# Expert down-projection weights loaded in two halves, with the hidden columns regrouped so that the first half is usable early

A Trainium2 kernel in raw Bass, reviewed for correctness before it was run.

## The reference

~~~python
import jax, jax.numpy as jnp
from jax import lax
import numpy as np
D_MODEL = 1024
BATCH = 1
SEQ = 256
DEPTH = 1
HEAD_DIM = 64
RWKV_HEADS = 8
RWKV_WIDTH = RWKV_HEADS * HEAD_DIM
DECAY_LORA = 64
AAA_LORA = 64
GATE_LORA = 128
RWKV_PROJ_WIDTH = 3 * RWKV_WIDTH + DECAY_LORA + AAA_LORA + GATE_LORA
GN_EPS = 64e-5
MOBA_HEADS = 8
MOBA_WIDTH = MOBA_HEADS * HEAD_DIM
MOBA_BLOCK = 256
MOBA_TOP_K = 3
MOBA_Q_CHUNK = 64
IN_WIDTH = RWKV_PROJ_WIDTH + 3 * MOBA_WIDTH + 2 * D_MODEL
N_EXPERTS = 32
EXPERT_TOP_K = 4
D_FF = D_MODEL
SWIGLU_LIMIT = 7.0
SWIGLU_ALPHA = 1.702
RMS_EPS = 1e-5
GATE_NEG = -1e30
kernel_name = "hybrid_rwkv7_moba_moe_adaln_block"
def rms_norm(x, g):
    xf = x.astype(jnp.float32)
    y = xf * lax.rsqrt(jnp.mean(xf * xf, axis=-1, keepdims=True) + RMS_EPS)
    return (y * g.astype(jnp.float32)).astype(x.dtype)
def rwkv7_mixer(p, mu, w0, w2, a0, a2, g2, k_k, k_a, r_k, ln_w, ln_b):
    B, T, _ = p.shape
    H, N = RWKV_HEADS, HEAD_DIM
    p_prev = jnp.pad(p, ((0, 0), (1, 0), (0, 0)))[:, :-1]
    ps = p + (p_prev - p) * mu
    cuts = [RWKV_WIDTH, 2 * RWKV_WIDTH, 3 * RWKV_WIDTH,
            3 * RWKV_WIDTH + DECAY_LORA, 3 * RWKV_WIDTH + DECAY_LORA + AAA_LORA]
    r, k, v, xw, xa, xg = jnp.split(ps, cuts, axis=-1)
    w = -jax.nn.softplus(-(w0 + jnp.tanh(xw) @ w2)) - 0.5
    a = jax.nn.sigmoid(a0 + xa @ a2)
    g = jax.nn.sigmoid(xg) @ g2
    f32 = jnp.float32
    kk = (k * k_k).astype(f32).reshape(B, T, H, N)
    kk = kk / jnp.maximum(jnp.sqrt(jnp.sum(kk * kk, axis=-1, keepdims=True)), 1e-12)
    k = k * (1 + (a - 1) * k_a)
    decay = jnp.exp(-jnp.exp(w.astype(f32))).reshape(B, T, H, N)
    r_h = r.astype(f32).reshape(B, T, H, N)
    k_h = k.astype(f32).reshape(B, T, H, N)
    v_h = v.astype(f32).reshape(B, T, H, N)
    a_h = a.astype(f32).reshape(B, T, H, N)
    vec_a = -kk
    vec_b = kk * a_h
    def step(S, inp):
        r_t, w_t, k_t, v_t, a_t, b_t = inp
        sa = jnp.einsum('bhij,bhj->bhi', S, a_t)
        S = S * w_t[:, :, None, :] + sa[..., None] * b_t[:, :, None, :] + v_t[..., None] * k_t[:, :, None, :]
        return S, jnp.einsum('bhij,bhj->bhi', S, r_t)
    xs = tuple(jnp.moveaxis(t, 1, 0) for t in (r_h, decay, k_h, v_h, vec_a, vec_b))
    _, y = lax.scan(step, jnp.zeros((B, H, N, N), f32), xs)
    y = jnp.moveaxis(y, 0, 1)
    mean = jnp.mean(y, axis=-1, keepdims=True)
    var = jnp.mean(jnp.square(y - mean), axis=-1, keepdims=True)
    y = ((y - mean) * lax.rsqrt(var + GN_EPS)).reshape(B, T, H * N)
    y = y * ln_w.astype(f32) + ln_b.astype(f32)
    bonus = jnp.sum(r_h * k_h * r_k.astype(f32), axis=-1, keepdims=True) * v_h
    y = y + bonus.reshape(B, T, H * N)
    return (y * g.astype(f32)).astype(p.dtype)
def moba_attention(q, k, v):
    B, T, H, Dh = q.shape
    BS, QC = MOBA_BLOCK, MOBA_Q_CHUNK
    NB = -(-T // BS)
    Tp = NB * BS
    pad = ((0, 0), (0, Tp - T), (0, 0), (0, 0))
    q, k, v = jnp.pad(q, pad), jnp.pad(k, pad), jnp.pad(v, pad)
    scale = Dh ** -0.5
    k_blk = k.reshape(B, NB, BS, H, Dh).transpose(0, 3, 1, 2, 4)
    v_blk = v.reshape(B, NB, BS, H, Dh).transpose(0, 3, 1, 2, 4)
    n_sel = min(MOBA_TOP_K, NB - 1)
    q_blk_id = jnp.arange(Tp) // BS
    if n_sel > 0:
        k_mean = jnp.mean(k_blk[:, :, :NB - 1].astype(jnp.float32), axis=3)
        gate = jnp.einsum('bthd,bhnd->bhtn', q.astype(jnp.float32), k_mean)
        past = jnp.arange(NB - 1)[None, :] < q_blk_id[:, None]
        gate = jnp.where(past, gate, GATE_NEG)
        _, sel_idx = lax.top_k(gate, n_sel)
    NC = Tp // QC
    q_c = q.reshape(B, NC, QC, H, Dh).transpose(1, 0, 3, 2, 4)
    b_ix = jnp.arange(B)[:, None, None, None]
    h_ix = jnp.arange(H)[None, :, None, None]
    key_off = jnp.arange(BS)
    def chunk(args):
        qc, ci = args
        start = ci * QC
        blk = start // BS
        q_off = start - blk * BS + jnp.arange(QC)
        k_own = lax.dynamic_index_in_dim(k_blk, blk, axis=2, keepdims=False)
        v_own = lax.dynamic_index_in_dim(v_blk, blk, axis=2, keepdims=False)
        s_own = jnp.einsum('bhqd,bhkd->bhqk', qc, k_own).astype(jnp.float32) * scale
        s_own = jnp.where(key_off[None, :] <= q_off[:, None], s_own, -jnp.inf)
        if n_sel == 0:
            p = jax.nn.softmax(s_own, axis=-1).astype(v.dtype)
            return jnp.einsum('bhqk,bhkd->bhqd', p, v_own)
        ic = lax.dynamic_slice_in_dim(sel_idx, start, QC, axis=2)
        k_sel = k_blk[b_ix, h_ix, ic]
        v_sel = v_blk[b_ix, h_ix, ic]
        s_sel = jnp.einsum('bhqd,bhqnkd->bhqnk', qc, k_sel).astype(jnp.float32) * scale
        s_sel = jnp.where((ic < blk)[..., None], s_sel, -jnp.inf)
        s = jnp.concatenate([s_sel.reshape(B, H, QC, n_sel * BS), s_own], axis=-1)
        p = jax.nn.softmax(s, axis=-1).astype(v.dtype)
        p_sel = p[..., :n_sel * BS].reshape(B, H, QC, n_sel, BS)
        p_own = p[..., n_sel * BS:]
        return (jnp.einsum('bhqnk,bhqnkd->bhqd', p_sel, v_sel)
                + jnp.einsum('bhqk,bhkd->bhqd', p_own, v_own))
    out = lax.map(chunk, (q_c, jnp.arange(NC)))
    out = out.transpose(1, 0, 3, 2, 4).reshape(B, Tp, H, Dh)
    return out[:, :T]
def moe_ffn(h, router_w, router_b, w_gate, b_gate, w_up, b_up, w_down, b_down):
    logits = (h @ router_w + router_b).astype(jnp.float32)
    top_v, top_i = lax.top_k(logits, EXPERT_TOP_K)
    top_w = jax.nn.softmax(top_v, axis=-1)
    comb = jnp.sum(jax.nn.one_hot(top_i, N_EXPERTS, dtype=jnp.float32) * top_w[..., None], axis=-2)
    comb = comb.astype(h.dtype)
    y = jnp.zeros_like(h)
    for e in range(N_EXPERTS):
        gt = jnp.minimum(h @ w_gate[e] + b_gate[e], SWIGLU_LIMIT)
        up = jnp.clip(h @ w_up[e] + b_up[e], -SWIGLU_LIMIT, SWIGLU_LIMIT)
        hid = (up + 1) * gt * jax.nn.sigmoid(SWIGLU_ALPHA * gt)
        y = y + comb[..., e:e + 1] * (hid @ w_down[e] + b_down[e])
    return y
def setup_inputs(seed: int = 0) -> dict:
    key = jax.random.key(seed)
    ks = jax.random.split(key, 32)
    D, F, E = D_MODEL, D_FF, N_EXPERTS
    nrm = lambda k, shape, s: jax.random.normal(k, shape, jnp.float32) * s
    return {
        "x": nrm(ks[0], (BATCH, SEQ, D), 1.0),
        "c": nrm(ks[1], (BATCH, D), 1.0),
        "w_ada": nrm(ks[2], (D, 6 * D), D ** -0.5),
        "b_ada": nrm(ks[3], (6 * D,), 0.02),
        "norm1_g": 1.0 + nrm(ks[4], (D,), 0.02),
        "w_in": nrm(ks[5], (D, IN_WIDTH), D ** -0.5),
        "rwkv_mu": jax.random.uniform(ks[6], (RWKV_PROJ_WIDTH,), jnp.float32),
        "rwkv_w0": jax.random.uniform(ks[7], (RWKV_WIDTH,), jnp.float32, -6.0, -1.0),
        "rwkv_w2": nrm(ks[8], (DECAY_LORA, RWKV_WIDTH), 0.1 * DECAY_LORA ** -0.5),
        "rwkv_a0": nrm(ks[9], (RWKV_WIDTH,), 0.5),
        "rwkv_a2": nrm(ks[10], (AAA_LORA, RWKV_WIDTH), 0.1 * AAA_LORA ** -0.5),
        "rwkv_g2": nrm(ks[11], (GATE_LORA, RWKV_WIDTH), GATE_LORA ** -0.5),
        "rwkv_k_k": 0.85 + nrm(ks[12], (RWKV_WIDTH,), 0.02),
        "rwkv_k_a": 1.0 + nrm(ks[13], (RWKV_WIDTH,), 0.02),
        "rwkv_r_k": nrm(ks[14], (RWKV_HEADS, HEAD_DIM), 0.1),
        "rwkv_ln_w": 1.0 + nrm(ks[15], (RWKV_WIDTH,), 0.02),
        "rwkv_ln_b": nrm(ks[16], (RWKV_WIDTH,), 0.02),
        "w_branch_a": nrm(ks[17], (RWKV_WIDTH, D), RWKV_WIDTH ** -0.5),
        "w_branch_b": nrm(ks[18], (MOBA_WIDTH, D), MOBA_WIDTH ** -0.5),
        "w_out": nrm(ks[19], (D, D), D ** -0.5),
        "norm2_g": 1.0 + nrm(ks[20], (D,), 0.02),
        "router_w": nrm(ks[21], (D, E), D ** -0.5),
        "router_b": nrm(ks[22], (E,), 0.01),
        "exp_w_gate": nrm(ks[23], (E, D, F), D ** -0.5),
        "exp_b_gate": nrm(ks[24], (E, F), 0.02),
        "exp_w_up": nrm(ks[25], (E, D, F), D ** -0.5),
        "exp_b_up": nrm(ks[26], (E, F), 0.02),
        "exp_w_down": nrm(ks[27], (E, F, D), F ** -0.5),
        "exp_b_down": nrm(ks[28], (E, D), 0.02),
        "normf_g": 1.0 + nrm(ks[29], (D,), 0.02),
    }
def reference(x, c, w_ada, b_ada, norm1_g, w_in, rwkv_mu, rwkv_w0, rwkv_w2, rwkv_a0, rwkv_a2,
              rwkv_g2, rwkv_k_k, rwkv_k_a, rwkv_r_k, rwkv_ln_w, rwkv_ln_b, w_branch_a, w_branch_b,
              w_out, norm2_g, router_w, router_b, exp_w_gate, exp_b_gate, exp_w_up, exp_b_up,
              exp_w_down, exp_b_down, normf_g):
    B, T, D = x.shape
    mod = (jax.nn.silu(c) @ w_ada + b_ada)[:, None, :]
    shift1, scale1, gate1, shift2, scale2, gate2 = jnp.split(mod, 6, axis=-1)
    cuts = [RWKV_PROJ_WIDTH, RWKV_PROJ_WIDTH + MOBA_WIDTH, RWKV_PROJ_WIDTH + 2 * MOBA_WIDTH,
            RWKV_PROJ_WIDTH + 3 * MOBA_WIDTH, RWKV_PROJ_WIDTH + 3 * MOBA_WIDTH + D]
    for _ in range(DEPTH):
        h = rms_norm(x, norm1_g) * (1 + scale1) + shift1
        proj = h @ w_in
        p_rwkv, q, k, v, g_a, g_b = jnp.split(proj, cuts, axis=-1)
        y_a = rwkv7_mixer(p_rwkv, rwkv_mu, rwkv_w0, rwkv_w2, rwkv_a0, rwkv_a2, rwkv_g2,
                          rwkv_k_k, rwkv_k_a, rwkv_r_k, rwkv_ln_w, rwkv_ln_b) @ w_branch_a
        heads = lambda t: t.reshape(B, T, MOBA_HEADS, HEAD_DIM)
        y_b = moba_attention(heads(q), heads(k), heads(v)).reshape(B, T, MOBA_WIDTH) @ w_branch_b
        mixed = (jax.nn.sigmoid(g_a) * y_a + jax.nn.sigmoid(g_b) * y_b) @ w_out
        x = x + gate1 * mixed
        h2 = rms_norm(x, norm2_g) * (1 + scale2) + shift2
        x = x + gate2 * moe_ffn(h2, router_w, router_b, exp_w_gate, exp_b_gate, exp_w_up,
                                exp_b_up, exp_w_down, exp_b_down)
    return rms_norm(x, normf_g)
_drawn_inputs = setup_inputs
def setup_inputs(seed=0):
    import zlib
    import numpy as np
    out = dict(_drawn_inputs(seed))
    spreads = {}
    factors = {'rwkv_w2': 3.357,
     'rwkv_ln_w': 10.514,
     'rwkv_ln_b': 11.446,
     'router_b': 9.14,
     'exp_b_gate': 8.0,
     'exp_b_up': 21.741,
     'exp_b_down': 8.0,
     'normf_g': 26.751,
     'norm2_g': 4.015}
    for name, (base, spread) in spreads.items():
        noise = np.random.default_rng([zlib.crc32(name.encode()), seed]).standard_normal(out[name].shape)
        drawn = base * np.exp(spread * noise) if base else spread * noise
        out[name] = __import__('jax').numpy.asarray(drawn.astype(out[name].dtype))
    for name, factor in factors.items():
        out[name] = (out[name] * factor).astype(out[name].dtype)
    return out
~~~

## The kernel before

This version passed the check below.

Parts that the change does not touch are left out, as marked.

~~~python
from contextlib import ExitStack, contextmanager
import concourse.bass as bass
from concourse import mybir
F32 = mybir.dt.float32
BF16 = mybir.dt.bfloat16
I32 = mybir.dt.int32
U32 = mybir.dt.uint32
ALU = mybir.AluOpType
ACT = mybir.ActivationFunctionType
AX_X = mybir.AxisListType.X
P = 128
D = 1024
T = 256
TT = T // P
KC = D // P
HD = 64
RH = 8
HP = RH // 2
W = RH * HD
NE = 32
TOPK = 4
SLOTS = 64
PAIRS = NE // 2
MORE = T // SLOTS - 1
MAX_TURNS = T * TOPK // SLOTS
LIMIT = 7.0
ALPHA = 1.702
RMS_EPS = 1e-5
GN_EPS = 64e-5
NEG = -1e30
LAM = 0.6065306597126334
SCALE = HD ** -0.5
MID = HD - 1
VECS = [("c", 8), ("norm1_g", 8), ("rwkv_mu", 14), ("rwkv_w0", 4), ("rwkv_a0", 4), ("rwkv_k_k", 4),
        ("rwkv_k_a", 4), ("rwkv_r_k", 4), ("rwkv_ln_w", 4), ("rwkv_ln_b", 4)]
NVEC = sum(n for _, n in VECS)
LOADS = [("ada", 512 * c, 512) for c in range(4)]
# ... lines 38 to 41 left out
U_WB, U_WA, U_OUT, N_UNITS = (len(LOADS) - _n for _n in (4, 3, 2, 0))
TILES = []
# ... lines 44 to 56 left out
AT_CHUNK = (32, 39)
for _c, _i in enumerate(AT_CHUNK):
    TILES.insert(_i + 1, ("R", None, 0, _c))
AFTER_CHUNKS = AT_CHUNK[1] + 7
WARM_A, WARM_B, WARM_C, WARM_D, WARM_E, WARM_F = 8, 5, 8, 2, 3, 2
AFTER_LORA, AFTER_R, AFTER_Q, AFTER_K, AFTER_V, AFTER_PT, AFTER_PV = 10, 12, 18, 23, 24, 30, 31
BY_VECTOR = ("mod", "yb")
def tile_at(kind, j):
    return [n for n, t in enumerate(TILES) if t[0] == kind and t[3] == j][0]
def reads(i, by_vector=False):
    return sum((t[0] in BY_VECTOR) == by_vector for t in TILES[:i])
def place(h):
    return (h % 2) * HP + h // 2
def level_index(c, k, what, g):
    return c * 34 + (k - 1) * 6 + {"T": 0, "N": 2, "M": 4}[what] + g
def block_kernel(nc, A, out, scratch):
    ctx = ExitStack()
    with ctx:
        def sb(name, n, dt=F32, parts=P):
            return ctx.enter_context(nc.sbuf_tensor(name, [parts, n], dt))
        ring = ctx.enter_context(nc.sbuf_tensor("ring", [P, 4, KC * D], F32))
        PS = ctx.enter_context(nc.psum_tensor("PS", [P, 8, 512], F32))
# ... lines 79 to 100 left out
        PR = PR_t[:, :].rearrange("p (j t) -> p j t", j=14)
        QK_t = sb("QK_t", 8 * T)
        QK = QK_t[:, :].rearrange("p (j t) -> p j t", j=8)
        VM_t = sb("VM_t", TT * 512)
        VM = VM_t[:, :].rearrange("p (a d) -> p a d", a=TT)
        GAB_t = sb("GAB_t", 16 * T)
        GAB = GAB_t[:, :].rearrange("p (j t) -> p j t", j=16)
        WG = sb("WG", 1024)
# ... lines 109 to 111 left out
        eye3 = sb("eye3", 32)
        selb_t = sb("selb", 2 * SLOTS, BF16)
        selb = selb_t[:, :].rearrange("p (b s) -> p b s", b=2)
        sh1c, s1c, sigc = small[:, 0:8], small[:, 8:16], small[:, 16:24]
        ss, rstd = small[:, 24:26], small[:, 26:28]
# ... lines 117 to 130 left out
        def unit(u):
            return ring[:, (u % 4) // 2, (u % 2) * 4096:(u % 2) * 4096 + 4096]
        TMP = ring[:, 2:4, :].rearrange("p a n -> p (a n)")
        heads = lambda a: a.rearrange("p (h t) -> p h t", h=RH)
        pairs = lambda a: a.rearrange("p (q t) -> p q t", q=HP)
        XS, Nm, Mm = (heads(TMP[:, 1024 * i:1024 * i + 1024]) for i in range(3))
        BK = TMP[:, 3072:7168].rearrange("p (h j a t) -> p h j a t", h=RH, j=2, a=2)
        TL = BK[:, :, 0, 0, :]
        ARz = TMP[:, 7168:9216].rearrange("p (q i a t) -> p q i a t", q=HP, i=2, a=2)
        Bf, K2f, SIGf, Af, KKf, Gf, VTf = (TMP[:, 9216 + 1024 * i:10240 + 1024 * i] for i in range(7))
        VT = VTf.rearrange("p (c d) -> p c d", c=TT)
# ... lines 142 to 150 left out
        PT = TMP[:, 3072:6144].rearrange("p (b h t) -> p b h t", b=3, h=RH)
        w2, a2, g2 = WG[:, 0:512], TMP[:, 512:1024], WG[:, 512:1024]
        Btok, Ktok = WG[:, 0:512], WG[:, 512:1024]
        YB = QK[:, 0:4, :]
# ... lines 155 to 158 left out
        YF = PR[:, 0:4, 1:257]
        BON = PR[:, 4:8, 1:257]
# ... lines 161 to 166 left out
        biasraw = GAB_t[0:96, 2048:4096]
        bias3 = norm2b.bitcast(BF16)
        bdown = lmask_t[:, 0:1024]
        combT = modrow[:, 0:T]
# ... lines 171 to 174 left out
        IX = QK_t[:, 80:96].bitcast(U32).rearrange("p (a e) -> p a e", a=2)
        IXF, EX = (QK_t[:, o:o + 8].rearrange("p (a e) -> p a e", a=2) for o in (96, 104))
        SM = QK_t[:, 112:114]
        OH = QK_t[:, 128:384].rearrange("p (a k e) -> p a k e", a=2, k=TOPK)
        MSK = QK_t[:, 384:448].rearrange("p (a e) -> p a e", a=2)
        COMB, POS = (QK_t[:, o:o + 68].rearrange("p (a e) -> p a e", a=2) for o in (448, 516))
        CNT = QK_t[:, 584:616]
        P1 = QK_t[:, 656:1168].rearrange("p (b a s) -> p b a s", b=2, a=TT)
        PW = QK_t[:, 1168:1680].rearrange("p (b a s) -> p b a s", b=2, a=TT)
        TAKEN = QK_t[:, 1680:1776].rearrange("p (t e) -> p t e", t=MORE)
        TURNSF, TURNS = QK_t[:, 1776:1809], QK_t[:, 1812:1845].bitcast(I32)
        xeF = modrow[:, 256:768].rearrange("p (k s) -> p k s", k=KC)
        P1F, PWF = (modrow[:, o:o + 256].rearrange("p (a s) -> p a s", a=TT) for o in (768, 1024))
        PWTF, OUTF = modrow[:, 1280:1536], lmask_t[:, 0:1024]
        PWT = VM_t[:, 0:512].rearrange("p (b t) -> p b t", b=2)
        sem = {}
        for n in """consts_ready x_loaded vecs_loaded bada_loaded lora_loaded router_loaded
                    ident_ready zeros_ready gate_folded comb_cleared bias_part bias_rest cum_ready ar_next
                    cols_done cols_ready sigc_ready scr_ready ss_ready rms_ready xn_ready xT_done hT_dve hT_act
                    mod_done modrow_ready modcols_done modcols_read
                    unit_free tile_done tile_read lora_shifted lora_act kk_sq norm_ready kkn_read centred decays
                    v_shifted ar_ready bon_ready att_centred att_exp att_ready yb_ready
                    auxa_full auxa_free auxb_full auxb_free
                    x_full x_read bk_full bk_read n_init m_init level_done level_read
                    u_full u_read y_full y_read s_full s_read
                    gn_mean gn_c gn_var gn_std yf_ready
                    bada_rest_loaded mod_read yb_read scratch_written mod_bcast norm2_loaded
                    z_full z_read mix_done x1_ready ss2_ready rms2_ready h2_ready h2T_full h2T_read
                    logits_full top_ready top_exp scale2_ready chosen_ready comb_ready pos_full combT_full combT_ready bias_loaded late_loaded
                    pool_chain dve_chain act_chain
                    gathering_ready weighted_ready pt_full pt_read gather_full gather_read out_read out_read_b combined sel_ready
                    gate_done up_half_done up_done down_done t1_ready sg_ready up_read hid_ready hidT_full hidT_read
                    prologue turns_listed
                    ov_onehot ov_gather ov_copied ov_gate ov_t1 ov_sg ov_up ov_hid ov_hidT ov_hidTc ov_down
                    ov_out ov_out_b ov_comb ov_place ov_gathering ov_uread
                    y_ready ss3_ready rms3_ready rstd3_ready result_ready_b result_ready result_stored""".split():
            sem[n] = ctx.enter_context(nc.semaphore(n))
        unit_full = [ctx.enter_context(nc.semaphore(f"unit_full{i}")) for i in range(4)]
        w_full = [ctx.enter_context(nc.semaphore(f"w_full{i}")) for i in range(4)]
        AUX = ["zw", "za", "g", "kk", "vt", "s0", "s1a", "s1b", "tok", "bonus", "pt0", "pt1", "pt2", "pv"]
        def aux(name):
            n = AUX.index(name)
            full, free = ("auxa_full", "auxa_free") if n % 2 == 0 else ("auxb_full", "auxb_free")
            b = 0 if n % 2 == 0 else 2
            return PS[:, b:b + 2, :].rearrange("p a n -> p (a n)"), sem[full], sem[free], n // 2
        @contextmanager
        def further_turns(engine, e):
            first = engine.value_load(TURNS[0:1, bass.ds(e, 1)], min_val=1, max_val=MAX_TURNS)
            end = engine.value_load(TURNS[0:1, bass.ds(e + 1, 1)], min_val=1, max_val=MAX_TURNS)
            with engine.If(end > first):
                with engine.Fori(first, end) as c:
                    yield c
        block = ctx.enter_context(nc.Block())
        @block.sync
        def _(sp):
            def load_unit(u):
                if u >= 4:
                    sp.wait_ge(sem["unit_free"], u - 3)
                kind, c0, w = LOADS[u]
                name = dict(ada="w_ada", wa="w_branch_a", wb="w_branch_b", out="w_out").get(kind, "w_in")
                src = A[name][c0:c0 + 512, :] if w == D else A[name][:, c0:c0 + w]
                k = src.shape[0] // P
                sp.dma_start(unit(u)[:, 0:k * w].rearrange("p (k n) -> p k n", k=k),
                             src.rearrange("(k p) n -> p k n", p=P)).then_inc(unit_full[u % 4], 16)
            load_unit(0)
            row = 0
            for name, n in VECS:
                src = A[name]
                if name == "c":
                    src = src[0]
                elif name == "rwkv_r_k":
                    src = src.rearrange("h n -> (h n)")
                sp.dma_start(colrows[row:row + n, :], src.rearrange("(a b) -> a b", b=P)).then_inc(sem["vecs_loaded"], 16)
                row += n
            load_unit(1)
            sp.dma_start(x3[:, :, :], A["x"][0].rearrange("(a p) d -> p a d", p=P)).then_inc(sem["x_loaded"], 16)
            load_unit(2)
            load_unit(3)
            bias = A["b_ada"].rearrange("(v g n) -> g v n", v=6, g=4)
            for g in range(4):
                sp.dma_start(bada0[32 * g:32 * g + 32, :].rearrange("p (v n) -> p v n", v=2),
                             bias[g:g + 1, 0:2, :].broadcast_to([32, 2, 256])).then_inc(sem["bada_loaded"], 16)
            load_unit(4)
            load_unit(5)
            sp.dma_start(w2[0:64], A["rwkv_w2"]).then_inc(sem["lora_loaded"], 16)
            sp.dma_start(a2[64:128], A["rwkv_a2"]).then_inc(sem["lora_loaded"], 16)
            sp.dma_start(g2, A["rwkv_g2"]).then_inc(sem["lora_loaded"], 16)
            sp.dma_start(rw, A["router_w"].rearrange("(k p) e -> p k e", p=P)).then_inc(sem["router_loaded"], 16)
            sp.dma_start(rbias, A["router_b"].rearrange("(a e) -> a e", a=1).broadcast_to([P, NE])).then_inc(sem["router_loaded"], 16)
            for g in range(4):
                sp.dma_start(modrest[32 * g:32 * g + 32, :, :], bias[g:g + 1, 2:6, :].broadcast_to([32, 4, 256])).then_inc(sem["bada_rest_loaded"], 16)
            for u in range(6, N_UNITS):
                load_unit(u)
            WEIGHTS = [A["exp_w_gate"], A["exp_w_up"], A["exp_w_down"]]
            DONE = [sem["gate_done"], sem["up_done"], sem["down_done"]]
            def load_matrix(e, kind, slot):
                sp.dma_start(ring[:, slot, :].rearrange("p (k n) -> p k n", k=KC),
                             WEIGHTS[kind][bass.ds(e, 1), :, :].rearrange("a (k p) n -> p (a k) n", p=P)).then_inc(w_full[slot], 16)
            sp.wait_ge(sem["yf_ready"], 1)
            load_matrix(0, 2, 2)
            load_matrix(1, 0, 3)
            sp.wait_ge(sem["unit_free"], N_UNITS)
            load_matrix(0, 0, 0)
            load_matrix(0, 1, 1)
            FURTHER = [sem["ov_gate"], sem["ov_up"], sem["ov_down"]]
            turns = [None]
            def wait_used(e, kind):
                if kind == 0:
                    turns[0] = sp.value_load(TURNS[0:1, bass.ds(e + 1, 1)], min_val=1, max_val=MAX_TURNS)
                sp.wait_ge(DONE[kind], e + 1)
                sp.wait_ge(FURTHER[kind], turns[0])
            sp.wait_ge(sem["turns_listed"], 1)
            with sp.Fori(0, 7) as i:
                for q in range(4, 16):
                    wait_used(4 * i + (q - 4) // 3, (q - 4) % 3)
                    load_matrix(4 * i + q // 3, q % 3, q % 4)
            for m in range(88, 96):
                wait_used((m - 4) // 3, (m - 4) % 3)
                load_matrix(m // 3, m % 3, m % 4)
            sp.wait_ge(sem["result_ready"], 1)
            sp.dma_start(out[0, 0:P, :], x3[:, 0, :]).then_inc(sem["result_stored"], 16)
            sp.wait_ge(sem["result_ready_b"], 1)
            sp.dma_start(out[0, P:T, :], x3[:, 1, :]).then_inc(sem["result_stored"], 16)
            sp.wait_ge(sem["result_stored"], 32)
        @block.gpsimd
        def _(pool):
# ... lines 301 to 305 left out
            link(nc.gpsimd.memset(ident, 1.0))
            link(nc.gpsimd.affine_select(out=ident, in_=ident, compare_op=ALU.is_equal, fill=0.0, base=0,
                                         pattern=[[-1, P]], channel_multiplier=1))
            pool.sem_inc(sem["ident_ready"], 1)
# ... lines 310 to 315 left out
            for i in range(7):
                b = 1 << i
                v = same[:, i, :].rearrange("p (n b) -> p n b", b=b)
                link(nc.gpsimd.affine_select(out=v, in_=v, compare_op=ALU.is_ge, fill=0.0, base=0,
                                             pattern=[[-b, P // b], [0, b]], channel_multiplier=1))
                link(nc.gpsimd.affine_select(out=v, in_=v, compare_op=ALU.is_ge, fill=0.0, base=b - 1,
                                             pattern=[[b, P // b], [0, b]], channel_multiplier=-1))
            link(nc.gpsimd.tensor_copy(blk, same[:, 6, :]))
            for m, base, f, p in ((maskU[:, 0, :], -1, 1, -1), (maskU[:, 1, :], 0, 1, -1), (maskL, -1, -1, 1)):
                link(nc.gpsimd.affine_select(out=m, in_=ones, compare_op=ALU.is_ge, fill=0.0, base=base,
                                             pattern=[[f, P]], channel_multiplier=p))
            link(nc.gpsimd.memset(negmask, 0.0))
            link(nc.gpsimd.affine_select(out=negmask, in_=negmask, compare_op=ALU.is_ge, fill=NEG, base=0,
                                         pattern=[[-1, P]], channel_multiplier=1))
            link(nc.gpsimd.tensor_tensor(lmask, same[:, 1:8, :], same[:, 0:7, :], ALU.subtract))
# ... lines 331 to 342 left out
            pool.wait_ge(sem["auxb_free"], AUX.index("bonus") // 2 + 1)
            b4 = lambda name: over(col(name, 0, 4), T)
            link(nc.gpsimd.tensor_tensor(BON, BON, b4("rwkv_ln_b"), ALU.add))
            link(nc.gpsimd.tensor_tensor(BON, BON, pairs(Gf), ALU.mult))
            nc.gpsimd.tensor_tensor(pairs(Gf), pairs(Gf), b4("rwkv_ln_w"), ALU.mult).then_inc(sem["gate_folded"], 1)
            for c in range(TT):
                for q in range(HP):
                    hs = slice(2 * q, 2 * q + 2)
                    pool.wait_ge(sem["bk_read"], HP * c + q + 1)
                    if c and q == 0:
                        pool.wait_ge(sem["u_full"], 1)
                    link(nc.gpsimd.tensor_tensor(Nm[:, hs, :], BK[:, hs, 0, 0, :], lmask[:, 0:1, :].broadcast_to([P, 2, P]), ALU.mult))
# ... lines 355 to 364 left out
            pool.wait_ge(sem["auxb_full"], AUX.index("pv") // 2 + 1)
            for dst, r in ((gate1b, 0), (shift2b, 2), (scale2b, 4)):
                src = scratch[r:r + 2, :].rearrange("(o a) n -> o (a n)", o=1)
                pool.dma_start(dst, src.broadcast_to([P, D])).then_inc(sem["mod_bcast"], 16)
            pool.wait_ge(sem["auxb_free"], AUX.index("bonus") // 2 + 1)
            pool.dma_start(norm2b, A["norm2_g"].rearrange("(a n) -> a n", a=1).broadcast_to([P, D])).then_inc(sem["norm2_loaded"], 16)
# ... lines 371 to 374 left out
            for j in range(3):
                rows = slice(32 * j, 32 * j + 32)
                pool.dma_start(biasraw[rows, 0:D], A["exp_b_gate"]).then_inc(sem["bias_loaded"], 16)
                pool.dma_start(biasraw[rows, D:2 * D], A["exp_b_up"]).then_inc(sem["bias_loaded"], 16)
            pool.dma_start(bdown[0:NE], A["exp_b_down"]).then_inc(sem["bias_loaded"], 16)
            for j in range(3):
                link(nc.gpsimd.tensor_copy(eye3[32 * j:32 * j + 32, :], ident[0:32, 0:32]))
            for n, rows in enumerate((slice(0, 96), slice(64, 96))):
                pool.wait_ge(sem["bias_part"], (1, 3)[n])
                nc.gpsimd.tensor_tensor(biasraw[rows], biasraw[rows], bias3[rows], ALU.subtract).then_inc(sem["bias_rest"], 1)
                pool.wait_ge(sem["bias_rest"], n + 1)
            def select(k, e):
                nc.gpsimd.tensor_copy(selb[0:96, k, :], eye3[0:96, bass.ds(e, 1)].broadcast_to([96, SLOTS])).then_inc(sem["sel_ready"], 1)
            for k in range(2):
                select(k, k)
# ... lines 390 to 398 left out
        def _(act):
# ... lines 400 to 413 left out
            def read_tiles(a, b):
                for i in range(a, b):
# ... lines 416 to 431 left out
                    else:
                        dst, f = GAB[:, j, :], ACT.Sigmoid
                    nc.scalar.activation(dst, src, f).then_inc(sem["tile_read"], 1)
            def read_aux(name, dst, f=ACT.Copy, biases=None, **kw):
                ps, full, free, uses = aux(name)
                act.wait_ge(full, uses + 1)
# ... lines 438 to 482 left out
            def take(rows):
                nc.scalar.activation(bias3[rows], biasraw[rows], ACT.Copy).then_inc(sem["bias_part"], 1)
            act.wait_ge(sem["bias_loaded"], 16 * 7)
            act.wait_ge(sem["scale2_ready"], 1)
# ... lines 487 to 507 left out
            with act.Fori(0, PAIRS // 2) as i:
                for pp in range(2):
# ... lines 510 to 514 left out
                    for k in range(2):
# ... lines 516 to 524 left out
                        with further_turns(act, e) as c:
                            act.wait_ge(sem["ov_gather"], c)
                            nc.scalar.activation(PWTF, PS[:, 0, 0:T], ACT.Copy)
                            nc.scalar.activation(xeF, PS[:, 1:3, :].rearrange("p b (k t) -> p (b k) t", t=P)[:, :, 0:SLOTS], ACT.Copy).then_inc(sem["ov_copied"], 1)
                            act.wait_ge(sem["ov_t1"], c)
                            nc.scalar.activation(sg, t1, ACT.Sigmoid, scale=ALPHA).then_inc(sem["ov_sg"], 1)
                            act.wait_ge(sem["ov_hidT"], c)
                            nc.scalar.activation(hidT.rearrange("p q s -> p (q s)"), PS[:, 0, :], ACT.Copy).then_inc(sem["ov_hidTc"], 1)
                            act.wait_ge(sem["ov_down"], c + 1)
                            nc.scalar.activation(OUTF[0:64, 0:512], PS[0:64, 3, :], ACT.Copy).then_inc(sem["ov_out"], 1)
            for a in range(TT):
# ... lines 536 to 541 left out
        def _(dve):
            n = [0]
            V = nc.vector
# ... lines 545 to 814 left out
            with dve.Fori(0, PAIRS // 2) as i:
                for pp in range(2):
                    p = 2 * i + pp
                    for k in range(2):
# ... lines 819 to 823 left out
                        for h in range(2):
                            s = slice(T * h, T * h + T)
                            dve.wait_ge(sem["up_done" if h else "up_half_done"], e + 1)
                            V.tensor_scalar(u_sb[:, s], PS[:, 1 + h, 0:T], LIMIT, -LIMIT, ALU.min, ALU.max).then_inc(sem["up_read"], 1)
                            dve.wait_ge(sem["up_read"], 2 * e + h + 2)
# ... lines 829 to 834 left out
                        with further_turns(dve, e) as c:
                            V.tensor_scalar(POS[:, :, bass.ds(e, 1)], POS[:, :, bass.ds(e, 1)], -float(SLOTS), None, ALU.add).then_inc(sem["ov_place"], 1)
                            dve.wait_ge(sem["ov_place"], c)
                            for a in range(TT):
# ... lines 839 to 841 left out
                            for a in range(TT):
                                last = V.tensor_tensor(PWF[:, a, 0:SLOTS], P1F[:, a, 0:SLOTS], COMB[:, a, bass.ds(e, 1)].broadcast_to([P, SLOTS]), ALU.mult)
                            last.then_inc(sem["ov_onehot"], 1)
                            dve.wait_ge(sem["ov_gate"], c + 1)
                            V.tensor_scalar(t1, PS[:, 0, :], LIMIT, None, ALU.min).then_inc(sem["ov_t1"], 1)
                            dve.wait_ge(sem["ov_sg"], c)
                            V.tensor_tensor(t1, t1, sg, ALU.mult)
                            dve.wait_ge(sem["ov_up"], c + 1)
                            V.tensor_scalar(u_sb.rearrange("p (h n) -> p h n", h=2), PS[:, 1:3, 0:T], LIMIT, -LIMIT, ALU.min, ALU.max).then_inc(sem["ov_uread"], 1)
                            dve.wait_ge(sem["ov_uread"], c)
                            V.scalar_tensor_tensor(out=hid, in0=u_sb, scalar=1.0, in1=t1, op0=ALU.add, op1=ALU.mult).then_inc(sem["ov_hid"], 1)
                            dve.wait_ge(sem["ov_down"], c + 1)
                            V.tensor_copy(OUTF[0:64, 512:1024], PS[64:128, 3, :]).then_inc(sem["ov_out_b"], 1)
            dve.wait_ge(sem["late_loaded"], 32)
# ... lines 856 to 872 left out
        def _(pe):
            M = nc.tensor
# ... lines 875 to 880 left out
            def full(n):
                pe.wait_ge(unit_full[n % 4], 16 * (n // 4 + 1))
            def modulate(n, bank, c0, part=(0, KC)):
                for step in range(2 * part[0], 2 * part[1]):
                    i, k = step // KC, step % KC
# ... lines 886 to 1032 left out
            for c in range(TT):
# ... lines 1034 to 1056 left out
                for k in range(1, 7):
# ... lines 1058 to 1068 left out
                    for what in ("NM" if k < 6 else "N"):
                        for g in range(2):
# ... lines 1071 to 1075 left out
                            last.then_inc(sem["level_done"], 1)
                tile(at + 5, half[0])
                pe.wait_ge(sem["level_read"], level_index(c, 6, "N", 1) + 1)
                pe.wait_ge(sem["tile_read"], reads(AT_CHUNK[c] + 2))
                for h in range(RH):
                    v = slice(HD * h, HD * h + HD)
                    for i in range(2):
                        t = slice(64 * i, 64 * i + 64)
                        last = M.matmul(PS[t, 0, v], Nm[:, h, t], Rs[:, v], start=True, stop=True)
                last.then_inc(sem["u_full"], 1)
                tile(at + 5, half[1])
                pe.wait_ge(sem["u_read"], c + 1)
                for h in range(RH):
                    v = slice(HD * h, HD * h + HD)
                    r = slice(64 * (h % 2), 64 * (h % 2) + 64)
                    o = PS[r, 2, P * (h // 2):P * (h // 2) + P]
                    M.matmul(o, Us[:, v], BK[:, h, 0, 1, :], start=True, stop=False)
                    last = M.matmul(o, VT[:, c, v], BK[:, h, 1, 1, :], start=False, stop=(c == 0))
                    if c:
                        last = M.matmul(o, S1[:, h // 2, :], ARz[:, h // 2, h % 2, 1, :], start=False, stop=True)
                last.then_inc(sem["y_full"], 1)
                if c == 0:
                    for h in range(RH):
                        v = slice(HD * h, HD * h + HD)
                        o = PS[64 * (h % 2):64 * (h % 2) + 64, 3, HD * (h // 2):HD * (h // 2) + HD]
                        M.matmul(o, Btok[:, v], Us[:, v], start=True, stop=False)
                        last = M.matmul(o, Ktok[:, v], VT[:, 0, v], start=False, stop=True)
                    last.then_inc(sem["s_full"], 1)
                tile(at + 6)
            pe.wait_ge(sem["y_read"], TT)
            for h in range(2):
# ... lines 1107 to 1139 left out
            for a in range(TT):
# ... lines 1141 to 1148 left out
                for i in range(2):
                    t = slice(64 * i, 64 * i + 64)
                    for k in range(KC):
                        last = M.matmul(PS[t, 2 * a, 0:NE], h2T[:, k, P * a + 64 * i:P * a + 64 * i + 64], rw[:, k, :],
# ... lines 1153 to 1157 left out
            M.matmul(PS[:, 1, 0:32], strict, MSK[:, 0, :], start=True, stop=True)
            M.matmul(PS[:, 1, 32:64], ones, MSK[:, 0, :], start=True, stop=False)
            M.matmul(PS[:, 1, 32:64], strict, MSK[:, 1, :], start=False, stop=True)
            M.matmul(PS[:, 1, 64:96], ones, MSK[:, 0, :], start=True, stop=False)
            M.matmul(PS[:, 1, 64:96], ones, MSK[:, 1, :], start=False, stop=True).then_inc(sem["pos_full"], 1)
            keep_warm(WARM_D, 3)
            pe.wait_ge(sem["comb_ready"], 1)
# ... lines 1165 to 1169 left out
            pe.wait_ge(sem["bias_loaded"], 16 * 7)
            for a in range(TT):
                for h in range(2):
                    M.matmul(PS[:, 4 + 2 * a + h, :], combT[:, P * a:P * a + P], bdown[:, 512 * h:512 * h + 512], start=True, stop=True)
            def transpose_weights(weighted):
                for a in range(TT):
                    last = M.transpose(PS[:, 0, P * a:P * a + P], weighted[:, a, :], ident)
                return last
            def gather(gathering, done):
                for k in range(KC):
                    o = PS[:, 1 + k // 4, P * (k % 4):P * (k % 4) + P]
                    for a in range(TT):
                        last = M.matmul(o, h2[:, a, P * k:P * k + P], gathering[:, a, :], start=(a == 0), stop=(a == TT - 1))
                last.then_inc(sem[done], 1)
            def combine(weighted, expert_out, done, tell_each=False):
                for a in range(TT):
                    for h in range(2):
                        last = M.matmul(PS[:, 4 + 2 * a + h, :], weighted[:, P * a:P * a + P], expert_out[:, 512 * h:512 * h + 512],
                                        start=False, stop=True, skip_group_check=True)
                    if tell_each or a == TT - 1:
                        last.then_inc(sem[done], 1)
            bias_of = {"gate": 0, "up": D}
            def project(what, slot, x, bank, c0, n, done, steps=range(KC + 1), sel=None):
                w = ring[:, slot, :].rearrange("p (k n) -> p k n", k=KC)
                for s in steps:
                    for h in range(2):
                        o = PS[64 * h:64 * h + 64, bank, 0:n]
                        if s < KC:
                            last = M.matmul(o, x[:, s, :], w[:, s, 512 * h + c0:512 * h + c0 + n],
                                            start=(s == 0), stop=False, tile_position=(0, 64 * h))
                        else:
                            at = bias_of[what] + 512 * h + c0
                            last = M.matmul(o, selb[0:96, sel, :], bias3[0:96, at:at + n], start=False, stop=True, tile_position=(0, 64 * h))
                if done:
                    last.then_inc(sem[done], 1)
            def transpose_hidden(h):
                for q in (2 * h, 2 * h + 1):
                    last = M.transpose(PS[:, 0, P * q:P * q + P], hid[:, P * q:P * q + P], ident)
                return last
            def down(slot, qs, last_done):
                w = ring[:, slot, :].rearrange("p (k n) -> p k n", k=KC)
                for q in qs:
                    for f in range(2):
                        for h in range(2):
                            last = M.matmul(PS[64 * h:64 * h + 64, 3, :], hidT[:, q, 64 * f:64 * f + 64],
                                            w[:, 4 * f + q, 512 * h:512 * h + 512], start=(q == 0 and f == 0), stop=(q == 3 and f == 1),
                                            tile_position=(0, 64 * h))
                if last_done:
                    last.then_inc(sem[last_done], 1)
            pe.wait_ge(sem["prologue"], 1)
            pe.wait_ge(sem["bias_part"], 4)
            pe.wait_ge(sem["turns_listed"], 1)
            for name in ("ov_gate", "ov_up", "ov_down"):
                pe.sem_inc(sem[name], 1)
            with pe.Fori(0, PAIRS // 2) as i:
                for pp in range(2):
                    p = 2 * i + pp
                    pe.wait_ge(sem["weighted_ready"], p + 1)
                    pe.wait_ge(sem["hidT_read"], 4 * p + 1)
                    transpose_weights(PW[:, pp]).then_inc(sem["pt_full"], 1)
                    pe.wait_ge(sem["up_read"], 4 * p + 1)
                    gather(P1[:, pp], "gather_full")
                    pe.wait_ge(sem["gather_read"], p + 1)
                    for k in range(2):
                        e = 2 * p + k
                        m = 3 * (2 * pp + k)
                        x = xe[:, pp, :, 64 * k:64 * k + 64]
                        fill = lambda j: 16 * (3 * i + j // 4 + 1)
                        pe.wait_ge(w_full[m % 4], fill(m))
                        if k:
                            pe.wait_ge(sem["hidT_read"], 4 * p + 3)
                        pe.wait_ge(sem["sel_ready"], e + 1)
                        project("gate", m % 4, x, 0, 0, 512, "gate_done", sel=k)
                        if k == 0:
                            pe.wait_ge(sem["out_read"], 2 * p + 1)
                            pe.wait_ge(sem["out_read_b"], 2 * p + 1)
                            combine(PWT[:, 1 - pp], OUTe, "combined")
                        pe.wait_ge(w_full[(m + 1) % 4], fill(m + 1))
                        if k:
                            pe.wait_ge(sem["up_read"], 4 * p + 3)
                        project("up", (m + 1) % 4, x, 1, 0, T, "up_half_done", sel=k)
                        project("up", (m + 1) % 4, x, 2, T, T, None, steps=range(0, 6), sel=k)
                        pe.wait_ge(sem["hid_ready"], 2 * e + 1)
                        transpose_hidden(0).then_inc(sem["hidT_full"], 1)
                        project("up", (m + 1) % 4, x, 2, T, T, "up_done", steps=range(6, KC + 1), sel=k)
                        pe.wait_ge(w_full[(m + 2) % 4], fill(m + 2))
                        pe.wait_ge(sem["hidT_read"], 2 * e + 2)
                        if k:
                            pe.wait_ge(sem["out_read"], e + 1)
                            pe.wait_ge(sem["out_read_b"], e + 1)
                        down((m + 2) % 4, (0, 1), None)
                        pe.wait_ge(sem["hid_ready"], 2 * e + 2)
                        transpose_hidden(1).then_inc(sem["hidT_full"], 1)
                        pe.wait_ge(sem["hidT_read"], 2 * e + 3)
                        down((m + 2) % 4, (2, 3), "down_done")
                        with further_turns(pe, e) as c:
                            pe.wait_ge(sem["ov_onehot"], c)
                            transpose_weights(PWF)
                            gather(P1F, "ov_gather")
                            pe.wait_ge(sem["ov_copied"], c)
                            project("gate", m % 4, xeF, 0, 0, 512, "ov_gate", sel=k)
                            project("up", (m + 1) % 4, xeF, 1, 0, T, None, sel=k)
                            project("up", (m + 1) % 4, xeF, 2, T, T, "ov_up", sel=k)
                            pe.wait_ge(sem["ov_hid"], c)
                            transpose_hidden(0)
                            transpose_hidden(1).then_inc(sem["ov_hidT"], 1)
                            pe.wait_ge(sem["ov_hidTc"], c)
                            pe.wait_ge(sem["out_read"], e + 2)
                            pe.wait_ge(sem["out_read_b"], e + 2)
                            down((m + 2) % 4, (0, 1, 2, 3), "ov_down")
                            pe.wait_ge(sem["ov_out"], c)
                            pe.wait_ge(sem["ov_out_b"], c)
                            combine(PWTF, OUTF, "ov_comb")
            pe.wait_ge(sem["out_read"], NE + 1)
            pe.wait_ge(sem["out_read_b"], NE + 1)
            combine(PWT[:, 1], OUTe, "y_ready", tell_each=True)
_INS = ["x", "c", "w_ada", "b_ada", "norm1_g", "w_in", "rwkv_mu", "rwkv_w0", "rwkv_w2", "rwkv_a0", "rwkv_a2",
# ... lines 1287 to 1289 left out
def kernel(**inputs):
    import concourse.bacc as bacc
    import numpy as np
    from concourse.bass_utils import run_bass_kernel_spmd
    nc = bacc.Bacc("TRN2", target_bir_lowering=False, num_devices=1)
    arrays, aps = {}, {}
    for name in _INS:
        a = np.ascontiguousarray(inputs[name])
        arrays[f"in_{name}"] = a
        aps[name] = nc.dram_tensor(f"in_{name}", a.shape, mybir.dt.from_np(a.dtype), kind="ExternalInput").ap()
    out = nc.dram_tensor("out_0", (1, T, D), F32, kind="ExternalOutput").ap()
    scratch = nc.dram_tensor("mod_rows", (8, 512), F32, kind="Internal").ap()
# ... lines 1302 to 1305 left out
~~~

## The change

Each expert's down matrix is fetched by two DMAs of four row chunks, so the tensor engine can begin the down projection once the first 2 MiB has landed. To make the first two hidden blocks need only row chunks 0–3, gate and up columns are regrouped into quarters, and `down` picks its chunk as `4 * (q // 2) + 2 * f + q % 2`. A new semaphore `down_half` announces the first half, while the slot's `w_full` announces the second and is now waited for just before blocks 2 and 3.

~~~diff
--- before.py
+++ after.py
@@ -204,9 +204,9 @@
                     pool_chain dve_chain act_chain
                     gathering_ready weighted_ready pt_full pt_read gather_full gather_read out_read out_read_b combined sel_ready
                     gate_done up_half_done up_done down_done t1_ready sg_ready up_read hid_ready hidT_full hidT_read
                     prologue turns_listed
-                    ov_onehot ov_gather ov_copied ov_gate ov_t1 ov_sg ov_up ov_hid ov_hidT ov_hidTc ov_down
+                    down_half ov_onehot ov_gather ov_copied ov_gate ov_t1 ov_sg ov_up ov_hid ov_hidT ov_hidTc ov_down
                     ov_out ov_out_b ov_comb ov_place ov_gathering ov_uread
                     y_ready ss3_ready rms3_ready rstd3_ready result_ready_b result_ready result_stored""".split():
             sem[n] = ctx.enter_context(nc.semaphore(n))
         unit_full = [ctx.enter_context(nc.semaphore(f"unit_full{i}")) for i in range(4)]
@@ -267,10 +267,15 @@
                 load_unit(u)
             WEIGHTS = [A["exp_w_gate"], A["exp_w_up"], A["exp_w_down"]]
             DONE = [sem["gate_done"], sem["up_done"], sem["down_done"]]
             def load_matrix(e, kind, slot):
-                sp.dma_start(ring[:, slot, :].rearrange("p (k n) -> p k n", k=KC),
-                             WEIGHTS[kind][bass.ds(e, 1), :, :].rearrange("a (k p) n -> p (a k) n", p=P)).then_inc(w_full[slot], 16)
+                dst = ring[:, slot, :].rearrange("p (k n) -> p k n", k=KC)
+                src = WEIGHTS[kind][bass.ds(e, 1), :, :].rearrange("a (k p) n -> p (a k) n", p=P)
+                if kind == 2:
+                    sp.dma_start(dst[:, 0:4, :], src[:, 0:4, :]).then_inc(sem["down_half"], 16)
+                    sp.dma_start(dst[:, 4:8, :], src[:, 4:8, :]).then_inc(w_full[slot], 16)
+                else:
+                    sp.dma_start(dst, src).then_inc(w_full[slot], 16)
             sp.wait_ge(sem["yf_ready"], 1)
             load_matrix(0, 2, 2)
             load_matrix(1, 0, 3)
             sp.wait_ge(sem["unit_free"], N_UNITS)
@@ -1187,20 +1192,20 @@
                         last = M.matmul(PS[:, 4 + 2 * a + h, :], weighted[:, P * a:P * a + P], expert_out[:, 512 * h:512 * h + 512],
                                         start=False, stop=True, skip_group_check=True)
                     if tell_each or a == TT - 1:
                         last.then_inc(sem[done], 1)
-            bias_of = {"gate": 0, "up": D}
+            quarters = lambda a: a.rearrange("p (j h n) -> p j h n", j=2, h=2)
+            bias_of = {"gate": quarters(bias3[:, 0:D]), "up": quarters(bias3[:, D:2 * D])}
             def project(what, slot, x, bank, c0, n, done, steps=range(KC + 1), sel=None):
                 w = ring[:, slot, :].rearrange("p (k n) -> p k n", k=KC)
+                js = slice(c0 // T, (c0 + n) // T)
                 for s in steps:
                     for h in range(2):
                         o = PS[64 * h:64 * h + 64, bank, 0:n]
                         if s < KC:
-                            last = M.matmul(o, x[:, s, :], w[:, s, 512 * h + c0:512 * h + c0 + n],
-                                            start=(s == 0), stop=False, tile_position=(0, 64 * h))
+                            last = M.matmul(o, x[:, s, :], quarters(w[:, s, :])[:, js, h, :], start=(s == 0), stop=False, tile_position=(0, 64 * h))
                         else:
-                            at = bias_of[what] + 512 * h + c0
-                            last = M.matmul(o, selb[0:96, sel, :], bias3[0:96, at:at + n], start=False, stop=True, tile_position=(0, 64 * h))
+                            last = M.matmul(o, selb[0:96, sel, :], bias_of[what][0:96, js, h, :], start=False, stop=True, tile_position=(0, 64 * h))
                 if done:
                     last.then_inc(sem[done], 1)
             def transpose_hidden(h):
                 for q in (2 * h, 2 * h + 1):
@@ -1211,9 +1216,9 @@
                 for q in qs:
                     for f in range(2):
                         for h in range(2):
                             last = M.matmul(PS[64 * h:64 * h + 64, 3, :], hidT[:, q, 64 * f:64 * f + 64],
-                                            w[:, 4 * f + q, 512 * h:512 * h + 512], start=(q == 0 and f == 0), stop=(q == 3 and f == 1),
+                                            w[:, 4 * (q // 2) + 2 * f + q % 2, 512 * h:512 * h + 512], start=(q == 0 and f == 0), stop=(q == 3 and f == 1),
                                             tile_position=(0, 64 * h))
                 if last_done:
                     last.then_inc(sem[last_done], 1)
             pe.wait_ge(sem["prologue"], 1)
@@ -1251,16 +1256,17 @@
                         project("up", (m + 1) % 4, x, 2, T, T, None, steps=range(0, 6), sel=k)
                         pe.wait_ge(sem["hid_ready"], 2 * e + 1)
                         transpose_hidden(0).then_inc(sem["hidT_full"], 1)
                         project("up", (m + 1) % 4, x, 2, T, T, "up_done", steps=range(6, KC + 1), sel=k)
-                        pe.wait_ge(w_full[(m + 2) % 4], fill(m + 2))
+                        pe.wait_ge(sem["down_half"], 16 * (e + 1))
                         pe.wait_ge(sem["hidT_read"], 2 * e + 2)
                         if k:
                             pe.wait_ge(sem["out_read"], e + 1)
                             pe.wait_ge(sem["out_read_b"], e + 1)
                         down((m + 2) % 4, (0, 1), None)
                         pe.wait_ge(sem["hid_ready"], 2 * e + 2)
                         transpose_hidden(1).then_inc(sem["hidT_full"], 1)
+                        pe.wait_ge(w_full[(m + 2) % 4], fill(m + 2))
                         pe.wait_ge(sem["hidT_read"], 2 * e + 3)
                         down((m + 2) % 4, (2, 3), "down_done")
                         with further_turns(pe, e) as c:
                             pe.wait_ge(sem["ov_onehot"], c)
~~~

## The check

The check is the build for the chip, then a run in the instruction-level simulator with its race detector on. The run must end, and the outputs must be finite and agree with the reference within bounds. The ways it can end:

A. it passes
B. a data race: two accesses to the same memory (SBUF, PSUM or DRAM) that nothing orders, a PSUM bank conflict among them
C. a semaphore race: a wait that different increments can meet, or an increment or clear that is not ordered with a wait and can change what the wait sees
D. deadlock or hang: instructions wait on each other for ever, whether the build finds the cycle, the simulator stops, or the run times out
E. NaN or inf turns up in an output or on the way
F. wrong values: finite, but they differ from the reference by more than the check allows
G. a read of memory that was never written or still holds another tile's data, or an access out of bounds
H. the build refuses the kernel: no space, an operand or instruction that the hardware rules do not allow, or a check of the builder such as low-precision accumulation
I. the chip stops the program with an error

## The review, before the run

**Column regrouping.** `quarters` splits 1024 columns as `j*512 + h*256 + n`. Gate uses `js = 0:2`, so partition half h, free index `256j + n`, holds column `512j + 256h + n`. Up uses `js = 0:1` into bank 1 and `1:2` into bank 2, which matches gate elementwise. The bias view uses the same split.

After the transpose, block q and half f hold columns `512(q//2) + 256f + 128(q%2) + p`. That is row chunk `4*(q//2) + 2f + q%2`, exactly the new index. Blocks 0 and 1 touch chunks 0–3 and blocks 2 and 3 touch 4–7. Values are safe; only the accumulation order moves.

**Shapes.** The moving operand becomes `[K, 2, 256]` (or `[K, 1, 256]`) against a flat output of 512 (or 256) columns. Element counts agree, the partition step stays in dim 0, and one output fits one 2 KiB bank. A small builder risk remains if it wants equal ranks.

**Counts on `w_full`.** Each load still adds 16 to its slot: directly for gate and up, through the second half for down. `fill(m)` is therefore unchanged. A slot is refilled only after `wait_used`, and the consumer's done count comes after its `w_full` wait, so each `w_full` has one DMA in flight. Safe.

**Slot reuse.** Both halves are issued after the wait for the previous user. The next load into a down slot waits for `down_done` and `ov_down`. Further turns read all eight chunks only after both waits have passed. Safe.

**PSUM.** Bank 3 is still started at `q == 0 and f == 0` and stopped at `q == 3 and f == 1`. The moved wait sits between the two calls and changes no bank ordering.

**Deadlock.** Both halves of down(e) are issued together, and neither waits for the matmuls that consume the first. `down_half` receives 32 × 16 = 512, and the last wait asks for 512. No cycle found.

**`down_half`: least trust.** All first halves, whatever their slot, share this one counter. PE waits with `pe.wait_ge(sem["down_half"], 16 * (e + 1))`. The question is whether the first half of e+1 can be in flight before that wait is met.

- Down(e+1) is matrix 3e+5, so SP waits for matrix 3e+1, which is up of expert e: `up_done >= e + 1`.
- PE increments `up_done` in the `project("up", ..., "up_done", ...)` line just before the `down_half` wait. Nothing SP waited for shows that first half e has landed.
- `FURTHER[1]` would add an order only if expert e has further turns. At 256·4/32 = 32 tokens per expert on average and 64 slots, most have none.

Worked for e = 0: `load_matrix(0, 2, 2)` issues the first +16 in the prologue. At q = 5 SP passes `up_done >= 1` and issues the first half of down(1) into slot 1, a second +16. PE may still be waiting for 16, and increments of either DMA can meet that wait.

The Trainium skill's DMA page says completion is not FIFO within an issuing engine and that a DMA's sixteen increments arrive separately. It also warns that two DMAs in flight on one semaphore can fill each other's count. PE could thus read slot 2 chunks 0–3 before they land.

The old wait did not have this problem, because the four `w_full` semaphores are per slot. Some other multi-DMA semaphores visible here, such as `bias_loaded` at `16 * 7` and `result_stored` at 32, are waited for only at their total.

Two semaphores by expert parity would close it: down(e+2) needs `up_done >= e + 2`, which PE reaches only after the wait for first half e. The same ambiguity could be reported as an unordered read of `ring`, but the ambiguous wait comes first. It would pass only if the detector treats one queue's DMAs as ordered.

Chances: A 0.20, B 0.07, C 0.65, D 0.01, E 0.01, F 0.02, G 0.01, H 0.03, I 0.00

Forecast: C

## The result

The version failed with a semaphore race.

~~~text
SemaphoreRace: SP (I-202) increments semaphore 219:down_half from 32 to 48 and is not ordered after PE (I-3980)'s wait for it >= 32, which can be met by SP (I-167) (incremented it to 32) and also by this update: on hardware the wait may pass after either.
~~~

## The repair

A later version passed the same check. Against the failing version:

~~~diff
--- before.py
+++ after.py
@@ -199,23 +199,24 @@
                     u_full u_read y_full y_read s_full s_read
                     gn_mean gn_c gn_var gn_std yf_ready
                     bada_rest_loaded mod_read yb_read scratch_written mod_bcast norm2_loaded
                     z_full z_read mix_done x1_ready ss2_ready rms2_ready h2_ready h2T_full h2T_read
                     logits_full top_ready top_exp scale2_ready chosen_ready comb_ready pos_full combT_full combT_ready bias_loaded late_loaded
                     pool_chain dve_chain act_chain
                     gathering_ready weighted_ready pt_full pt_read gather_full gather_read out_read out_read_b combined sel_ready
                     gate_done up_half_done up_done down_done t1_ready sg_ready up_read hid_ready hidT_full hidT_read
                     prologue turns_listed
-                    down_half ov_onehot ov_gather ov_copied ov_gate ov_t1 ov_sg ov_up ov_hid ov_hidT ov_hidTc ov_down
+                    ov_onehot ov_gather ov_copied ov_gate ov_t1 ov_sg ov_up ov_hid ov_hidT ov_hidTc ov_down
                     ov_out ov_out_b ov_comb ov_place ov_gathering ov_uread
                     y_ready ss3_ready rms3_ready rstd3_ready result_ready_b result_ready result_stored""".split():
             sem[n] = ctx.enter_context(nc.semaphore(n))
         unit_full = [ctx.enter_context(nc.semaphore(f"unit_full{i}")) for i in range(4)]
+        down_half = [ctx.enter_context(nc.semaphore(f"down_half{i}")) for i in range(2)]
         w_full = [ctx.enter_context(nc.semaphore(f"w_full{i}")) for i in range(4)]
         AUX = ["zw", "za", "g", "kk", "vt", "s0", "s1a", "s1b", "tok", "bonus", "pt0", "pt1", "pt2", "pv"]
         def aux(name):
             n = AUX.index(name)
             full, free = ("auxa_full", "auxa_free") if n % 2 == 0 else ("auxb_full", "auxb_free")
             b = 0 if n % 2 == 0 else 2
             return PS[:, b:b + 2, :].rearrange("p a n -> p (a n)"), sem[full], sem[free], n // 2
         @contextmanager
         def further_turns(engine, e):
@@ -261,47 +262,47 @@
             sp.dma_start(g2, A["rwkv_g2"]).then_inc(sem["lora_loaded"], 16)
             sp.dma_start(rw, A["router_w"].rearrange("(k p) e -> p k e", p=P)).then_inc(sem["router_loaded"], 16)
             sp.dma_start(rbias, A["router_b"].rearrange("(a e) -> a e", a=1).broadcast_to([P, NE])).then_inc(sem["router_loaded"], 16)
             for g in range(4):
                 sp.dma_start(modrest[32 * g:32 * g + 32, :, :], bias[g:g + 1, 2:6, :].broadcast_to([32, 4, 256])).then_inc(sem["bada_rest_loaded"], 16)
             for u in range(6, N_UNITS):
                 load_unit(u)
             WEIGHTS = [A["exp_w_gate"], A["exp_w_up"], A["exp_w_down"]]
             DONE = [sem["gate_done"], sem["up_done"], sem["down_done"]]
-            def load_matrix(e, kind, slot):
+            def load_matrix(e, kind, slot, odd):
                 dst = ring[:, slot, :].rearrange("p (k n) -> p k n", k=KC)
                 src = WEIGHTS[kind][bass.ds(e, 1), :, :].rearrange("a (k p) n -> p (a k) n", p=P)
                 if kind == 2:
-                    sp.dma_start(dst[:, 0:4, :], src[:, 0:4, :]).then_inc(sem["down_half"], 16)
+                    sp.dma_start(dst[:, 0:4, :], src[:, 0:4, :]).then_inc(down_half[odd], 16)
                     sp.dma_start(dst[:, 4:8, :], src[:, 4:8, :]).then_inc(w_full[slot], 16)
                 else:
                     sp.dma_start(dst, src).then_inc(w_full[slot], 16)
             sp.wait_ge(sem["yf_ready"], 1)
-            load_matrix(0, 2, 2)
-            load_matrix(1, 0, 3)
+            load_matrix(0, 2, 2, 0)
+            load_matrix(1, 0, 3, 1)
             sp.wait_ge(sem["unit_free"], N_UNITS)
-            load_matrix(0, 0, 0)
-            load_matrix(0, 1, 1)
+            load_matrix(0, 0, 0, 0)
+            load_matrix(0, 1, 1, 0)
             FURTHER = [sem["ov_gate"], sem["ov_up"], sem["ov_down"]]
             turns = [None]
             def wait_used(e, kind):
                 if kind == 0:
                     turns[0] = sp.value_load(TURNS[0:1, bass.ds(e + 1, 1)], min_val=1, max_val=MAX_TURNS)
                 sp.wait_ge(DONE[kind], e + 1)
                 sp.wait_ge(FURTHER[kind], turns[0])
             sp.wait_ge(sem["turns_listed"], 1)
             with sp.Fori(0, 7) as i:
                 for q in range(4, 16):
                     wait_used(4 * i + (q - 4) // 3, (q - 4) % 3)
-                    load_matrix(4 * i + q // 3, q % 3, q % 4)
+                    load_matrix(4 * i + q // 3, q % 3, q % 4, q // 3 % 2)
             for m in range(88, 96):
                 wait_used((m - 4) // 3, (m - 4) % 3)
-                load_matrix(m // 3, m % 3, m % 4)
+                load_matrix(m // 3, m % 3, m % 4, m // 3 % 2)
             sp.wait_ge(sem["result_ready"], 1)
             sp.dma_start(out[0, 0:P, :], x3[:, 0, :]).then_inc(sem["result_stored"], 16)
             sp.wait_ge(sem["result_ready_b"], 1)
             sp.dma_start(out[0, P:T, :], x3[:, 1, :]).then_inc(sem["result_stored"], 16)
             sp.wait_ge(sem["result_stored"], 32)
         @block.gpsimd
         def _(pool):
             n = [0]
             def link(ins):
@@ -1251,19 +1252,19 @@
                             combine(PWT[:, 1 - pp], OUTe, "combined")
                         pe.wait_ge(w_full[(m + 1) % 4], fill(m + 1))
                         if k:
                             pe.wait_ge(sem["up_read"], 4 * p + 3)
                         project("up", (m + 1) % 4, x, 1, 0, T, "up_half_done", sel=k)
                         project("up", (m + 1) % 4, x, 2, T, T, None, steps=range(0, 6), sel=k)
                         pe.wait_ge(sem["hid_ready"], 2 * e + 1)
                         transpose_hidden(0).then_inc(sem["hidT_full"], 1)
                         project("up", (m + 1) % 4, x, 2, T, T, "up_done", steps=range(6, KC + 1), sel=k)
-                        pe.wait_ge(sem["down_half"], 16 * (e + 1))
+                        pe.wait_ge(down_half[k], 16 * (p + 1))
                         pe.wait_ge(sem["hidT_read"], 2 * e + 2)
                         if k:
                             pe.wait_ge(sem["out_read"], e + 1)
                             pe.wait_ge(sem["out_read_b"], e + 1)
                         down((m + 2) % 4, (0, 1), None)
                         pe.wait_ge(sem["hid_ready"], 2 * e + 2)
                         transpose_hidden(1).then_inc(sem["hidT_full"], 1)
                         pe.wait_ge(w_full[(m + 2) % 4], fill(m + 2))
                         pe.wait_ge(sem["hidT_read"], 2 * e + 3)
~~~

## Which parts matter

Each of these was run through the same check:

- only the part of the repair at lines 213 to 213 (from `w_full = [ctx.enter_context(nc.semaphore(f"w_full{i}")) for i in range`) of the failing version: failed with a semaphore race, as before
- the repair without its part at lines 208 to 208 (from `down_half ov_onehot ov_gather ov_copied ov_gate ov_t1 ov_sg ov_up ov_h`) of the failing version: passed the check

## Why

**The fault.** The change gives the first half of every down matrix one counter:

`sp.dma_start(dst[:, 0:4, :], src[:, 0:4, :]).then_inc(sem["down_half"], 16)`

PE waits on that counter with `pe.wait_ge(sem["down_half"], 16 * (e + 1))`. Such a wait is ambiguous if the next increment can happen before the wait has passed and before the earlier increments are known to have landed. That can happen here.

**The counts.** The prologue call `load_matrix(0, 2, 2)` takes `down_half` from 0 to 16. In SP's first loop trip, `q = 5` loads down(1) and takes it to 32. Then `q = 8` loads down(2) and takes it to 48. By these values, I-167 is the first half of down(1), I-202 the first half of down(2), and PE's I-3980 is the wait of expert 1, `16 * (1 + 1) = 32`.

**What orders I-202.** At `q = 8`, SP runs `wait_used(1, 1)`, which waits for `up_done >= 2` and for `ov_up` to reach the listed turn. PE gives `up_done` its second increment in this line, just before the `down_half` wait:

`project("up", (m + 1) % 4, x, 2, T, T, "up_done", steps=range(6, KC + 1), sel=k)`

SP may therefore issue down(2) while PE still stands at its wait for 32. The `ov_up` wait would add an order only if expert 1 took further turns. The message says there was no order. Nor does anything else SP waits for before it issues down(2) show that down(1) has landed, so the wait for 32 can be met by either update, as the tool reports.

**The repair.** It creates two semaphores, `down_half0` and `down_half1`. `load_matrix` increments `down_half[odd]`, and PE waits with `pe.wait_ge(down_half[k], 16 * (p + 1))`. The next load on the same semaphore is now down(e+2), matrix 3e+8. SP issues it only after matrix 3e+4, the up matrix of expert e+1, is used: `up_done >= e + 2`. PE makes that increment after expert e's `down_half` wait in its own program order. The next increment is thus ordered after the wait, and at most one unawaited DMA is in flight per `down_half` semaphore. This is a cure, not a silencing. Each semaphore receives 16 × 16 = 256, and the last wait asks for `16 * (15 + 1) = 256`.

**What the runs of parts show.** Adding only the `down_half` list failed as before, since nothing used it. Leaving the old name in the list of semaphores passed, so its removal is tidying. The increment, its `odd` argument at the call sites and the PE wait were not run separately. They belong together, because the incrementing and waiting sides must name the same semaphore.

**What is not at fault.** The column regrouping, the new chunk index in `down`, the split DMA and the moved `w_full` wait are all unchanged in the passing version.

**What stays open.** The same code pattern exists at expert 0 (wait for 16, increment from 16 to 32), but the message names expert 1. Two explanations fit. Expert 0 may have had further turns, so that `ov_up` ordered the load of down(1). Or the checker may count down(0) as landed, since PE has already waited for gate(0) and up(0), which were issued later. The evidence does not choose between them.

## On a chip

It could do harm on a chip, though the window is narrow. The Trainium skill's page "DMA: Bandwidth & Descriptors" says a DMA's increments come separately from up to 16 engines, and reports stale reads when two DMAs in flight shared a semaphore. Here early engines of down(2) could make up for late ones of down(1), so PE would multiply with what slot 1 still holds of up(0) and give finite wrong values; by the issue order, that needs one engine to run ahead by its share of about 12 MiB of transfers, and no chip run is shown.

## The review in hindsight

The review was right in letter and cause. The deciding step was to name the matrix that SP waits for before loading down(e+1), "which is up of expert e", and to see that PE increments `up_done` just before the `down_half` wait. It also found the repair by expert parity and the reason it works.

The flaw is the worked trip: "Worked for e = 0 … PE could thus read slot 2 chunks 0–3 before they land." The tool named expert 1's wait for 32, and on a chip expert 0 is the safe case. In the prologue down(0) is issued before gate(0) and up(0), and PE waits for the `w_full` of both before its wait for 16. These transfers have 128 partitions outermost, so by the skill's DMA page each uses all 16 engines, and each engine's increment lands after that engine's earlier writes. Down(0) has then already landed.

From expert 1 on, down(e) is issued after gate(e) and up(e), so those waits say nothing about it. Listing the issue order against PE's earlier waits would have pointed to expert 1 and slot 1. The small risk it left on operand ranks is closed: the passing version keeps those operands.

## What to carry to other kernels

When a DMA is split and its first part gets a new semaphore, do not reuse the old wait arithmetic without checking how many increments can be in flight. For each wait on a DMA's semaphore, find what the issuer waits for before the next increment of that semaphore, and check that the consumer signals it after the wait, not just before, or that the earlier increments are known to have landed by then. If neither holds, rotate over enough semaphores that the next increment on the same one is ordered behind the wait; here two by expert parity passed where one failed.
